# A change to a kernel

A Trainium2 kernel in raw Bass. Each change is traced through the code before it is run; then its result is given, and at the end why.

## The inputs

From the reference program:

~~~python
D_MODEL = 1024
BATCH = 1
SEQ = 128
DEPTH = 1
DEC_BATCH = 1
DEC_SEQ = 512
PAST_LEN = 128
GRID_W = 64
NA_HEADS = 8
NA_HEAD_DIM = 64
NA_WIDTH = NA_HEADS * NA_HEAD_DIM
NA_KH = 8
NA_KW = 16
NA_QB = 16
NA_KB = NA_QB + NA_KW
NA_SCALE = NA_HEAD_DIM ** -0.5
Q_BLOCK = 128
M_HEADS = 4
M_DK = 128
M_DV = 128
M_WIDTH = M_HEADS * M_DV
M_CHUNK = 128
M_SCALE = M_DK ** -0.5
M_F_BIAS_LO = 3.0
M_F_BIAS_HI = 6.0
CONV_WIDTH = 512
CONV_K = 3
D_FF = ((8 * D_MODEL // 3 + 255) // 256) * 256
N_BRANCH = 3
N_MOD = 6
EPS = 1e-6
NEG = -1e30
SPLITS = ([NA_WIDTH] * 3
          + [M_HEADS * M_DK, M_HEADS * M_DK, M_WIDTH, M_WIDTH, 2 * M_HEADS, 2 * M_HEADS]
          + [CONV_WIDTH] * 3
          + [N_BRANCH * D_MODEL])
D_IN = sum(SPLITS)
SPLIT_IDX = np.cumsum(SPLITS)[:-1].tolist()
kernel_name = 'hybrid_na_mlstm_conv_diffusion_step'
~~~

The reference program's inputs, by name, type and shape:

~~~text
x_prompt: float32 [1, 128, 1024]
x_sample: float32 [1, 512, 1024]
c: float32 [1, 1024]
cache_k: float32 [1, 1, 8, 128, 64]
cache_v: float32 [1, 1, 8, 128, 64]
state_C: float32 [1, 1, 2, 4, 128, 128]
state_n: float32 [1, 1, 2, 4, 128]
state_m: float32 [1, 1, 2, 4]
c_ctx: float32 [1024]
w_ada: float32 [1, 1024, 6144]
b_ada: float32 [1, 6144]
g_pre_mix: float32 [1, 1024]
g_post_mix: float32 [1, 1024]
g_pre_ffn: float32 [1, 1024]
g_post_ffn: float32 [1, 1024]
w_in: float32 [1, 1024, 8208]
b_gate: float32 [1, 3072]
m_b_i: float32 [1, 2, 4]
m_b_f: float32 [1, 2, 4]
na_rpb: float32 [1, 8, 15, 31]
m_norm_g: float32 [1, 512]
conv_w: float32 [1, 3, 512]
w_br_na: float32 [1, 512, 1024]
w_br_m: float32 [1, 512, 1024]
w_br_cv: float32 [1, 512, 1024]
w_out: float32 [1, 1024, 1024]
w_ffn_gate: float32 [1, 1024, 2816]
w_ffn_up: float32 [1, 1024, 2816]
w_ffn_down: float32 [1, 2816, 1024]
~~~

## The kernel

This version passes the check below. Parts that the changes do not touch are left out, as marked.

~~~python
import concourse.bass as bass
from concourse import mybir
from contextlib import ExitStack
F32 = mybir.dt.float32
F32R = mybir.dt.float32r
ALU = mybir.AluOpType
ACT = mybir.ActivationFunctionType
X = mybir.AxisListType.X
P = 128
D = 1024
KD = D // P
CTX, LAT = 128, 512
T = LAT + CTX
HT = T // 2
TT = T // P
EPS = 1e-6
HEADS, DH = 8, 64
GRID, ROWS = 64, LAT // 64
QB, KB, KW = 16, 32, 16
NQB = GRID // QB
KSTART = [min(max(j * QB - KW // 2, 0), GRID - KB) for j in range(NQB)]
SHIFT = [16 - (j * QB - KSTART[j]) for j in range(NQB)]
BTYPE = [0, 1, 1, 2]
NKEY = ROWS * KB + CTX
MH, DK = 4, 128
CH = LAT // P
RW = 36
FF = 2816
FK = FF // P
UW = 256
BIG = 1e30
ROOM = 212832
NA_SCALE = DH ** -0.5
M_SCALE = DK ** -0.5
C_NAQ, C_NAK, C_NAV, C_MQ, C_MK, C_MV, C_MO, C_MIF = 0, 512, 1024, 1536, 2048, 2560, 3072, 3584
C_CB, C_CC, C_CX, C_GATE = 3600, 4112, 4624, 5136
R_BADA, R_GPM, R_GPF, R_BG, R_MG, R_CW, R_C = 0, 48, 56, 64, 88, 92, 104
NROWS = 120
DOWN_TILES = [2] + [4] * ((FK - 2) // 4)
DOWN_FIRST = [sum(DOWN_TILES[:i]) for i in range(len(DOWN_TILES))]
# ... lines 41 to 76 left out
UNITS = weight_units()
BLOCKS_HELD = 4
FIRST_ADA = 8
def parts_of(n):
    kind, _, kc, w = UNITS[n]
    if n < FIRST_ADA:
        return 0
    return 1 if kind == "mif" else kc * w // 1024
BLOCKS = [(n, p) for n in range(len(UNITS)) for p in range(parts_of(n))]
BLOCK_OF = {np_: b for b, np_ in enumerate(BLOCKS)}
def block_shape(b):
    kind, _, kc, w = UNITS[BLOCKS[b][0]]
    if kind == "br":
        return 4, UW
    if kind in ("v", "mv", "out", "down"):
        return 2, 512
    return KD, P
UNIT_OF = {(k, w): n for n, (k, w, _, _) in enumerate(UNITS)}
NA_UNITS = ([("lat", hp, j) for hp in (0, 1) for j in range(NQB)] + [("ctx", 0, 0)]
            + [("lat", hp, j) for hp in (2, 3) for j in range(NQB)] + [("ctx", 1, 0)])
ML_UNITS = []
# ... lines 98 to 100 left out
for st in range(CH):
# ... lines 102 to 104 left out
def is_ada(b):
    return UNITS[BLOCKS[b][0]][0] == "ada"
def drain_engine(kind, what):
    return "V" if kind in ("cx", "cb", "br", "mif", "ada_col", "ada_pair", "fu", "kout", "out", "down") else "A"
FIRST_DOWN = ([0, 1], [2, 3, 4])
def make_plan():
    plan, groups = [], []
    def group(kind, unit, *what, bank=None):
        g = len(groups)
        groups.append(dict(kind=kind, unit=unit, what=what, eng=drain_engine(kind, what),
                           bank=g % 4 if bank is None else bank))
        plan.append(("group", g))
        return g
    def tiles(n):
        kind = UNITS[n][0]
        for f in range(2 if kind != "mif" else 1):
            for h in range(2):
                yield lambda f=f, h=h: group(kind, n, f, h)
    ahead = [0]
    def use(n, *parts):
        split_to(BLOCK_OF[n, parts[0]] + BLOCKS_HELD)
        for p in parts:
            plan.append(("use", BLOCK_OF[n, p]))
    def split_to(end):
        while ahead[0] < min(end, len(BLOCKS)):
            b = ahead[0]
            ahead[0] += 1
            plan.append(("split", b))
            if is_ada(b):
                while len(pending) >= 2:
                    group("ada_col", pending.pop(0))
                plan.append(("use", b))
                group("ada_row", BLOCKS[b][0])
                pending.append(BLOCKS[b][0])
# ... lines 139 to 167 left out
    def first_rows(i):
        group("ada_row", 2 * i, bank=4)
        group("ada_row", 2 * i + 1, bank=5)
        group("ada_pair", 2 * i + 1, bank=6)
# ... lines 172 to 190 left out
    while UNITS[n][0] != "out":
# ... lines 192 to 220 left out
        if kind == "k":
            if which == 0:
                N = len(NA_UNITS)
# ... lines 224 to 266 left out
    def ff_group(k, i, f, h):
        group(k, UNIT_OF[(k, i)], f, h, bank=(4 if k == "fu" else 0) + 2 * h + f)
# ... lines 269 to 313 left out
FF_FIRST, FF_ROUNDS = 2, FK // 2 - 4
FF_BODY = PLAN[_rounds[FF_FIRST - 1]:_rounds[FF_FIRST]]
PROGRAM = PLAN[:_rounds[FF_FIRST - 1]] + [("ff_loop",)] + PLAN[_rounds[FF_FIRST - 1 + FF_ROUNDS]:]
GROUPS_A_ROUND = 8
DRAINS_A_ROUND = 4
assert BLOCKS_HELD == 4
def drains(eng, g):
    return sum(1 for x in GROUPS[:g + 1] if x["eng"] == eng)
def last_user(bank, g):
    prev = [i for i in range(g) if GROUPS[i]["bank"] == bank]
    return prev[-1] if prev else None
# ... lines 325 to 340 left out
def hi_ready(b):
    return sum(1 for i in range(b + 1) if not is_ada(i))
# ... lines 343 to 364 left out
STORED = list(dict.fromkeys(origin(b) for b in range(len(BLOCKS))))
STORED_AT = {o: i for i, o in enumerate(STORED)}
ADA = [n for n, u in enumerate(UNITS) if u[0] == "ada"]
def ada_slot(n):
    return ADA.index(n) % 2
RELEASE = [release_of(b) for b in range(len(BLOCKS))]
LAST = {}
for _g, _x in enumerate(GROUPS):
    LAST[(_x["kind"], UNITS[_x["unit"]][1] if _x["kind"] not in ("kout",) else 0, _x["what"])] = _g
def gid(kind, which, *what):
    return LAST[(kind, which, what)]
def program(nc, a, out, vline):
    ctx = ExitStack()
    with ctx:
        base = (nc.sbuf_base + 31) // 32 * 32
        ctx.enter_context(nc.sbuf_tensor("whole", [P, ROOM // 4], F32))
        def at(name, shape, offset, dt=F32):
            size = 4
            for n in shape[1:]:
                size *= n
            assert offset + size <= ROOM, name
            return nc.alloc_sbuf_tensor_at(name, shape, dt, offset=base + offset)
        def chain(start, *items):
            got = []
            for name, shape, dt in items:
                got.append(at(name, shape, start, dt))
                size = 4
                for n in shape[1:]:
                    size *= n
                start += (size + 31) // 32 * 32
            return got, start
        (raw, w_hi, w_lo, h_hi, h_lo), R0 = chain(
            0, ("raw", [P, BLOCKS_HELD, 1024], F32), ("w_hi", [P, BLOCKS_HELD, 1024], F32R),
            ("w_lo", [P, BLOCKS_HELD, 1024], F32R),
            ("h_hi", [P, KD, T], F32R), ("h_lo", [P, KD, T], F32R))
        (cst, cols, mod, half_bg, cond, small, adarow, gbias, neghalf), R1 = chain(
            R0, ("cst", [P, 736], F32), ("cols", [P, NROWS], F32), ("mod", [P, 4, KD, 2], F32),
            ("half_bg", [P, 24], F32), ("cond", [P, KD, 32], F32),
            ("small", [P, 64], F32), ("adarow", [P, 2, UW], F32), ("gbias", [RW, 3], F32),
            ("neghalf", [P, 8], F32))
        ident = cst[:, 0:128]
        mask_m = cst[:, 128:384].rearrange("p (d t) -> p d t", d=2)
        mask_na = cst[:, 384:480].rearrange("p (y k) -> p y k", y=3)
        sel = cst[:, 480:736].rearrange("p (c m) -> p c m", c=2)
        (naq, nak, vtok, kct, bm, braw, sx, pt), _e = chain(
            R1, ("naq", [P, 4, T], F32), ("nak", [P, 4, T], F32), ("vtok", [P, 10, 512], F32),
            ("kct", [P, 4, CTX], F32), ("bm", [P, 3, 2, NKEY], F32),
            ("braw", [P, 2, 512], F32), ("sx", [P, 2, 2, NKEY], F32), ("pt", [P, 2, 2, NKEY], F32))
        MQ = ROOM - 10240 * 3 - 10336
        assert _e <= MQ, _e
        (mq, mk, mv, att), _ = chain(
            MQ, ("mq", [P, MH, T], F32), ("mk", [P, MH, T], F32), ("mv", [P, TT, MH, 129], F32),
            ("att", [P, 4, T], F32))
        vst = at("vst", [P, CH, 512], _e - 2 * 6144)
        xt = at("xt", [P, TT, D], R1)
        xnt = at("xnt", [P, KD, T], R1 + 20480)
        junk = at("junk", [P, D], R1 + 40960 + 2048)
        ada0 = at("ada0", [P, FIRST_ADA, KD * UW], ROOM - FIRST_ADA * KD * UW * 4)
        (bo_hi, bo_lo, cl, cout, hsum, mnat, mcols, dec, e_sb, st_sb, kw_sb, tmp_sb, num_sb, merged, gt), _e = chain(
            R1, ("bo_hi", [P, 4, T], F32R), ("bo_lo", [P, 4, T], F32R), ("cl", [P, 8, 129], F32),
            ("cout", [P, 2, 2, 129], F32), ("hsum", [P, TT, 512], F32), ("mnat", [RW, T], F32),
            ("mcols", [P, TT, 4, 8], F32), ("dec", [P, 8, CH], F32), ("e_sb", [P, 2, 2, P], F32),
            ("st_sb", [P, 2, 2, P], F32), ("kw_sb", [P, 2, 2, P], F32), ("tmp_sb", [P, 2, 129], F32),
            ("num_sb", [P, 2, 129], F32), ("merged", [P, KD, T], F32), ("gt", [P, 2, T], F32))
        assert _e <= MQ, (_e, MQ)
        MG = _e - 5120 - 20480
        cu = at("cu", [P, 2, T], MG)
        t1 = at("t1", [P, 2, T], MG + 5120)
        ib = at("ib", [RW, T], R1 + 20480 * 2 + 2048)
        lf = at("lf", [RW, T], R1 + 20480 * 2 + 2048 + 2560)
        st = [at(f"stat{i}", [RW, T], R1 + 2560 * i) for i in range(7)]
        mo = at("mo", [P, MH, T], MQ)
        hmt = at("hmt", [P, MH, T], MQ + 10240)
        g1 = at("g1", [P, 2, D], MQ + 20480)
        bb1 = at("bb1", [P, 2, D], MQ + 20480 + 10336)
        g2 = at("g2", [P, 2, D], R1 + 20480)
        bb2 = at("bb2", [P, 2, D], R1 + 20480 + 8192)
        x1 = at("x1", [P, TT, D], R1)
        (xb, xn, junk2), _e = chain(
            R1 + 20480 + 8192 + 27648, ("xb", [P, 2, D], F32), ("xn", [P, 2, D], F32), ("junk2", [P, D], F32))
        h32 = at("h32", [P, 2, KD, P], _e)
        (ff, sg, y2, yb, yb_junk), _e = chain(
            R1 + 20480 + 8192, ("ff", [P, FK, T], F32), ("sg", [P, 4, HT], F32),
            ("y2", [P, TT, 512], F32), ("yb", [P, 2, 512], F32), ("yb_junk", [P, 512], F32))
        assert _e <= ROOM
        ps = ctx.enter_context(nc.psum_tensor("ps", [P, 8, 512], F32))
        A = [ps[:, 4 + i, :] for i in range(4)]
        def sem(name):
            return ctx.enter_context(nc.semaphore(name))
        def sems(names):
            return [sem(n) for n in names.split()]
        const_in, cols_in, kc_in, gb_in = sems("const_in cols_in kc_in gb_in")
        ada_in = [sem(f"ada_in{i}") for i in range(FIRST_ADA)]
        x_in = [sem(f"x_in{t}") for t in range(TT)]
        raw_in = [sem(f"raw_in{i}") for i in range(BLOCKS_HELD)]
        vc_in, br0_in, br_in, state_in = sems("vc_in br0_in br_in state_in")
        v_out, v_in = sems("v_out v_in")
        bc1_in, bc2_in = sems("bc1_in bc2_in")
        xb_in = sems("xb_in0 xb_in1")
        hi_done, lo_done = sems("hi_done lo_done")
        gemm_done, part_done, first_done, act_drain, dve_drain = sems("gemm_done part_done first_done act_drain dve_drain")
        act_order, dve_order, pool_order = sems("act_order dve_order pool_order")
        cond_zero, cond_rd = sems("cond_zero cond_rd")
        x_sq, x_rstd, x_nrm, x_tr = sems("x_sq x_rstd x_nrm x_tr")
        xt_dve, xt_act = sems("xt_dve xt_act")
        mod_in, h_aff, h_hid, h_lod = sems("mod_in h_aff h_hid h_lod")
        bias_rd, bias_zero, mv_ones = sems("bias_rd bias_zero mv_ones")
        na_sc, na_add, na_max, na_exp, na_prob, na_tr, na_pt, na_pv, na_out = sems(
            "na_sc na_add na_max na_exp na_prob na_tr na_pt na_pv na_out")
        f_neg, f_exp, f_ln, s_exp_in, s_exp, nat_rd, ms_tr, ms_rd, m_fin = sems(
            "f_neg f_exp f_ln s_exp_in s_exp nat_rd ms_tr ms_rd m_fin")
        ml_a, ml_dm, ml_e, ml_kw, ml_st, ml_b, ml_tmp, ml_c, ml_h = sems(
            "ml_a ml_dm ml_e ml_kw ml_st ml_b ml_tmp ml_c ml_h")
        conv_rd, bo_hid, bo_lod, merged_add = sems("conv_rd bo_hid bo_lod merged_add")
        mo_rd, hm_sq, hm_rstd, hm_nrm, hm_tr, hm_out = sems("mo_rd hm_sq hm_rstd hm_nrm hm_tr hm_out")
        mg_hid, mg_lod, y0_sq, y_sq, y_rstd, x1_rd = sems("mg_hid mg_lod y0_sq y_sq y_rstd x1_rd")
        x1_sq, x1_rstd, xn_rd, n2_tr, n2_ev, n2_hid, n2_lod = sems("x1_sq x1_rstd xn_rd n2_tr n2_ev n2_hid n2_lod")
        ffs_hi, ffs_lo, z0_sq, z_sq, z_rstd, fin_rd = sems("ffs_hi ffs_lo z0_sq z_sq z_rstd fin_rd")
        stored, c_out = sem("stored"), sems("c_out0 c_out1")
        block = ctx.enter_context(nc.Block())
        def half(h):
            return slice(h * HT, (h + 1) * HT)
        def tok(t):
            return slice(t * P, (t + 1) * P)
        def wait_release(eng, b, rnd=0):
            kind, value = RELEASE[b]
            eng.wait_ge(dict(gemm=gemm_done, part=part_done, first=first_done)[kind], value + GROUPS_A_ROUND * rnd)
        def wait_lo(eng, b, rnd=0):
            eng.wait_ge(lo_done, hi_ready(b) + BLOCKS_HELD * rnd)
        def block_of(buf, b):
            kc, w = block_shape(b)
            return buf[:, b % BLOCKS_HELD, :].rearrange("p (k w) -> p k w", k=kc)
        def weight(buf, n, k, f=0):
            kind = UNITS[n][0]
            if kind == "br":
                return block_of(buf, BLOCK_OF[n, 0])[:, k, f * P:(f + 1) * P]
            if kind in ("v", "mv", "out", "down"):
                per = block_shape(BLOCK_OF[n, 0])[0]
                return block_of(buf, BLOCK_OF[n, k // per])[:, k % per, :]
            return block_of(buf, BLOCK_OF[n, f])[:, k, :]
        def source(b, rnd=0):
            i = STORED_AT[origin(b)]
            return a["w_blocks"][bass.ds(i + rnd * BLOCKS_HELD, 1), :, :].rearrange("b p w -> p (b w)")
        def row_to_all(name, c0):
            return bass.AP(a[name].tensor, c0, [[0, P], [1, D]])
        def load_bias(eng, landed, hp):
            eng.dma_start(braw[:, :, :], a["rpb"][hp]).then_inc(landed, 16)
        @block.sync
        def _(sp):
            sp.dma_start(cols[:, :], a["cols"]).then_inc(cols_in, 16)
            def load(b, rnd=0):
                if b >= BLOCKS_HELD and is_ada(b - BLOCKS_HELD):
                    wait_release(sp, b - BLOCKS_HELD)
                elif b >= BLOCKS_HELD:
                    wait_lo(sp, b - BLOCKS_HELD, rnd)
                sp.dma_start(raw[:, b % BLOCKS_HELD, :], source(b, rnd)).then_inc(raw_in[b % BLOCKS_HELD], 16)
            def load_x(t):
                if t >= 2:
                    sp.wait_ge(x1_rd, t - 1)
                src = a["x_sample"][0, tok(t), :] if t < CH else a["x_prompt"][0]
                sp.dma_start(xb[:, t % 2, :], src).then_inc(xb_in[t % 2], 16)
            for t in range(TT):
                src = a["x_sample"][0, tok(t), :] if t < CH else a["x_prompt"][0]
                sp.dma_start(xt[:, t, :], src).then_inc(x_in[t], 16)
                if t == 0:
                    sp.dma_start(cst[:, :], a["consts"]).then_inc(const_in, 16)
            for i in range(4):
                for j in (2 * i, 2 * i + 1):
# ... lines 533 to 535 left out
            for step in PROGRAM:
# ... lines 537 to 555 left out
                elif step[0] == "ml" and step[1] == 1 and ML_UNITS[step[2]][0] == CH:
# ... lines 557 to 559 left out
                    sp.dma_start(out["C"][0, 0, dr, 2 * hp:2 * hp + 2].rearrange("h d e -> d h e"),
                                 cout[:, n % 2, :, 0:128]).then_inc(c_out[n % 2], 16)
                    sp.dma_start(out["n"][0, 0, dr, 2 * hp:2 * hp + 2].rearrange("h d -> d h"),
                                 cout[:, n % 2, :, 128], allow_slow_non_contiguous=True).then_inc(c_out[n % 2], 16)
                elif step[0] == "xload":
                    sp.wait_ge(mg_lod, KD)
# ... lines 566 to 574 left out
            sp.wait_ge(m_fin, 1)
            sp.dma_start(out["m"][0, 0, 0, :].rearrange("(h o) -> h o", o=1), small[0:4, 40:41]).then_inc(stored, 16)
            sp.dma_start(out["m"][0, 0, 1, :].rearrange("(h o) -> h o", o=1), small[32:36, 40:41]).then_inc(stored, 16)
            for s in c_out:
                sp.wait_ge(s, 64)
            sp.wait_ge(stored, 16 * (2 + TT + 2))
        @block.gpsimd
        def _(pool):
            seen = [0]
            def link(ins):
                seen[0] += 1
                ins.then_inc(pool_order, 1)
                pool.wait_ge(pool_order, seen[0])
            def rstd(dst, src, width, n):
                link(nc.gpsimd.tensor_scalar(dst, src, 1.0 / n, EPS, ALU.mult, ALU.add))
                return nc.gpsimd.tensor_tensor(dst, dst, neghalf[:, 0:width], ALU.pow)
            link(nc.gpsimd.memset(neghalf[:, :], -0.5))
            nc.gpsimd.memset(cond[:, :, :], 0.0).then_inc(cond_zero, 1)
            pool.dma_start(gbias[:, :], a["gbias"]).then_inc(gb_in, 16)
            for t in range(TT):
                pool.wait_ge(x_sq, t + 1)
                rstd(small[:, 8 + t:9 + t], small[:, t:t + 1], 1, D).then_inc(x_rstd, 1)
            def bias(hp):
                if hp == 0:
# ... lines 599 to 613 left out
            for step in PROGRAM:
# ... lines 615 to 623 left out
                elif step[0] == "vout":
                    for t in range(CH):
                        pool.wait_ge(act_drain, drains("A", gid("v", 0, t)))
                        pool.dma_start(vline[tok(t), :], vst[:, t, :]).then_inc(v_out, 16)
                    pool.wait_ge(v_out, 16 * CH)
                    for j in range(NQB):
# ... lines 630 to 680 left out
        def _(act):
            seen = [0]
            def link(ins):
                seen[0] += 1
                ins.then_inc(act_order, 1)
                act.wait_ge(act_order, seen[0])
            def split_hi(b, rnd=0):
                s = b % BLOCKS_HELD
                act.wait_ge(raw_in[s], 16 * (b // BLOCKS_HELD + 1) + 16 * rnd)
                if b >= BLOCKS_HELD:
                    wait_release(act, b - BLOCKS_HELD, rnd)
                ins = nc.scalar.activation(w_hi[:, s, :], raw[:, s, :], ACT.Copy)
                ins.then_inc(hi_done, 1)
            def branch_hi(src, last_group, ready, k0):
                act.wait_ge(gemm_done, last_group + 1)
                act.wait_ge(*ready)
                for k in range(4):
                    nc.scalar.activation(bo_hi[:, k, :], src[:, k, :], ACT.Copy).then_inc(bo_hid, 1)
            def first_ff_hi(t):
                act.wait_ge(gemm_done, gid("fu", FK // 2 - 1, 1, 0 if t in FIRST_DOWN[0] else 1) + 1)
                act.wait_ge(dve_drain, drains("V", gid("fu", 0, 1, 1)))
                n = DOWN_TILES[0]
                nc.scalar.activation(h_hi[:, 0:n, tok(t)], ff[:, 0:n, tok(t)], ACT.Copy).then_inc(ffs_hi, 1)
            def ff_hi(o):
                kc, k0 = DOWN_TILES[o % 6], DOWN_FIRST[o % 6]
                if o < 2:
                    act.wait_ge(gemm_done, gid("fu", FK // 2 - 1, 1, 1) + 1)
                else:
                    wait_release(act, BLOCK_OF[UNIT_OF[("down", divmod(o - 2, 6))], 0])
                act.wait_ge(dve_drain, drains("V", gid("fu", FK // 2 - 1, 1, 1)))
                o2 = 4 * (o % 2)
                for k, n in ((0, kc // 2), (kc // 2, kc - kc // 2)):
                    nc.scalar.activation(h_hi[:, o2 + k:o2 + k + n, :], ff[:, k0 + k:k0 + k + n, :],
                                         ACT.Copy).then_inc(ffs_hi, 1)
            def drain(g, rnd=0):
                x = GROUPS[g]
# ... lines 717 to 733 left out
                elif kind == "v":
                    t, = x["what"]
                    act.wait_ge(gemm_done, g + 1)
                    dst = vst[:, t, :] if t < CH else vtok[:, 8, :]
                    nc.scalar.activation(dst, ps[:, x["bank"], :], ACT.Copy).then_inc(act_drain, 1)
                elif kind in ("mq", "k", "mk"):
                    dst, sc = dict(mq=(mq, M_SCALE), k=(nak, 1.0), mk=(mk, 1.0))[kind]
                    f, h = x["what"]
                    act.wait_ge(gemm_done, g + 1)
                    nc.scalar.activation(dst[:, 2 * which + f, half(h)], bank, ACT.Copy, scale=sc).then_inc(act_drain, 1)
                elif kind == "mv":
                    t, = x["what"]
                    act.wait_ge(gemm_done, g + 1)
                    nc.scalar.activation(mv[:, t, :, 0:128], ps[:, x["bank"], :].rearrange("p (h d) -> p h d", h=MH),
                                         ACT.Copy).then_inc(act_drain, 1)
                elif kind == "cc":
                    f, h = x["what"]
                    act.wait_ge(gemm_done, g + 1)
                    act.wait_ge(conv_rd, 2 * which)
                    nc.scalar.activation(cu[:, f, half(h)], bank, ACT.Copy).then_inc(act_drain, 1)
                elif kind == "cb":
                    f, h = x["what"]
                    if h == 1:
                        act.wait_ge(dve_drain, drains("V", g))
                        act.wait_ge(ms_rd, 3)
                        nc.scalar.activation(bo_hi[:, 2 * which + f, :], t1[:, f, :], ACT.Copy).then_inc(bo_hid, 1)
                elif kind == "gate":
                    f, h = x["what"]
# ... lines 762 to 767 left out
                    nc.scalar.activation(gt[:, f, half(h)], bank, ACT.Tanh, scale=0.5,
                                         bias=half_bg[:, t:t + 1]).then_inc(act_drain, 1)
                elif kind == "mo":
                    f, h = x["what"]
# ... lines 772 to 774 left out
                elif kind == "ada_row":
                    act.wait_ge(gemm_done, g + 1)
                    nc.scalar.activation(adarow[:, ada_slot(n), 0:UNITS[n][3]], ps[:, x["bank"], 0:UNITS[n][3]],
                                         ACT.Copy).then_inc(act_drain, 1)
                elif kind == "fg":
                    f, h = x["what"]
# ... lines 781 to 799 left out
            for step in PROGRAM:
# ... lines 801 to 810 left out
                elif step[0] == "xsq":
                    t = step[1]
                    act.wait_ge(x_in[t], 16)
                    nc.scalar.activation(junk[:, :], xt[:, t, :], ACT.Square,
                                         accum_out=small[:, t:t + 1]).then_inc(x_sq, 1)
                    act.wait_ge(x_sq, t + 1)
                elif step[0] == "xturn":
                    t = step[1]
                    act.wait_ge(x_tr, 2 * t + 1)
                    nc.scalar.activation(xnt[:, 0:4, tok(t)], ps[:, 2 * (t % 2), :].rearrange("p (k c) -> p k c", k=4),
                                         ACT.Copy).then_inc(xt_act, 1)
                elif step[0] == "down_unit":
                    if step[1] < 11:
# ... lines 824 to 832 left out
                elif step[0] == "hsplit":
                    for k in (2 * step[1], 2 * step[1] + 1):
                        act.wait_ge(h_aff, k + 1)
                        nc.scalar.activation(h_hi[:, k, :], xnt[:, k, :], ACT.Copy).then_inc(h_hid, 1)
                elif step[0] == "na":
                    _, sub, s = step
                    if sub == 0 and s < len(NA_UNITS):
                        lat = NA_UNITS[s][0] == "lat"
                        act.wait_ge(na_max, s + 1)
                        b = s % 2
                        m = 2 if lat else 4
                        w = NKEY if lat else CTX
                        for i in range(m):
                            v = sx[:, b, i, :] if lat else sx[:, b, i // 2, (i % 2) * CTX:(i % 2 + 1) * CTX]
                            ins = nc.scalar.activation(v, v, ACT.Exp, bias=small[:, 16 + i:17 + i],
                                                       accum_out=small[:, 20 + i:21 + i])
                        ins.then_inc(na_exp, 1)
                        act.wait_ge(na_exp, s + 1)
                    if sub == 1 and 0 <= s - 1 < len(NA_UNITS):
                        n = s - 1
                        w = NKEY if NA_UNITS[n][0] == "lat" else 2 * CTX
                        act.wait_ge(na_tr, n + 1)
                        if n >= 2:
                            act.wait_ge(na_pv, n - 1)
                        nc.scalar.activation(pt[:, n % 2, :, 0:w], ps[:, 6:8, 0:w], ACT.Copy).then_inc(na_pt, 1)
                elif step[0] == "mstat":
                    act.wait_ge(f_neg, 1)
                    nc.scalar.activation(st[1][:, :], st[0][:, :], ACT.Exp).then_inc(f_exp, 1)
                    act.wait_ge(f_exp, 1)
                    nc.scalar.activation(st[2][:, :], st[1][:, :], ACT.Ln, bias=1.0).then_inc(f_ln, 1)
                elif step[0] == "mexp":
                    act.wait_ge(s_exp_in, 1)
                    for i in (4, 5, 2):
                        ins = nc.scalar.activation(st[i][:, :], st[i][:, :], ACT.Exp)
                    ins.then_inc(s_exp, 1)
                elif step[0] == "ml":
                    _, sub, n = step
                    ch, dr, hp, first, last = ML_UNITS[n]
                    b = n % 2
                    if sub == 0:
                        act.wait_ge(ml_a, n + 1)
                        if n == 0:
                            act.wait_ge(ms_rd, 3)
                        for i in range(2):
                            r = dr * 4 + 2 * hp + i
                            ins = nc.scalar.activation(kw_sb[:, b, i, :], A[2][:, i * P:(i + 1) * P], ACT.Copy,
                                                       scale=mcols[:, ch, 2, r:r + 1])
                        ins.then_inc(ml_kw, 1)
                        act.wait_ge(ml_dm, n + 1)
                        nc.scalar.activation(e_sb[:, b], e_sb[:, b], ACT.Exp, scale=-1.0).then_inc(ml_e, 1)
                    elif ch < CH:
                        act.wait_ge(ml_b, n + 1)
                        for i in range(2):
                            r = dr * 4 + 2 * hp + i
                            ins = nc.scalar.activation(tmp_sb[:, i, :], A[0][:, i * 129:(i + 1) * 129], ACT.Copy,
                                                       scale=mcols[:, ch, 1, r:r + 1])
                        ins.then_inc(ml_tmp, 1)
                elif step[0] == "out_split":
# ... lines 891 to 893 left out
                    for k in range(k0, k1):
                        nc.scalar.activation(h_hi[:, k, :], merged[:, k, :], ACT.Copy, scale=0.5).then_inc(mg_hid, 1)
                elif step[0] == "down_start":
                    first_ff_hi(step[1])
                elif step[0] == "square2":
                    t = step[1]
                    act.wait_ge(x1_rd, t + 1)
                    nc.scalar.activation(junk2[:, :], x1[:, t, :], ACT.Square,
                                         accum_out=small[:, 8 + t:9 + t]).then_inc(x1_sq, 1)
                    act.wait_ge(x1_sq, t + 1)
                elif step[0] == "scale2":
# ... lines 905 to 908 left out
                    nc.scalar.activation(xn[:, t % 2, :], x1[:, t, :], ACT.Copy,
                                         scale=small[:, 8 + t:9 + t]).then_inc(xn_rd, 1)
                elif step[0] == "split2":
                    t = step[1]
                    for hh in range(2):
                        act.wait_ge(n2_ev, 2 * t + hh + 1)
                        nc.scalar.activation(h_hi[:, 4 * hh:4 * hh + 4, tok(t)], h32[:, t % 2, 4 * hh:4 * hh + 4],
                                             ACT.Copy).then_inc(n2_hid, 1)
        @block.vector
        def _(dve):
            seen = [0]
            def link(ins):
                seen[0] += 1
                ins.then_inc(dve_order, 1)
                dve.wait_ge(dve_order, seen[0])
            def split_low(b, rnd=0):
                dve.wait_ge(hi_done, hi_ready(b) + BLOCKS_HELD * rnd)
                s = b % BLOCKS_HELD
                nc.vector.tensor_tensor(w_lo[:, s, :], raw[:, s, :], w_hi[:, s, :].bitcast(F32),
                                        ALU.subtract).then_inc(lo_done, 1)
            def branch_lo(src, k0):
                for k in range(4):
                    dve.wait_ge(bo_hid, k0 + k + 1)
                    nc.vector.tensor_tensor(bo_lo[:, k, :], src[:, k, :], bo_hi[:, k, :].bitcast(F32),
                                            ALU.subtract).then_inc(bo_lod, 1)
            def ff_lo(o):
                kc, k0 = DOWN_TILES[o % 6], DOWN_FIRST[o % 6]
                o2 = 4 * (o % 2)
                for i, (k, n) in enumerate(((0, kc // 2), (kc // 2, kc - kc // 2))):
                    dve.wait_ge(ffs_hi, TT + 2 * o - 1 + i)
                    nc.vector.tensor_tensor(h_lo[:, o2 + k:o2 + k + n, :], ff[:, k0 + k:k0 + k + n, :],
                                            h_hi[:, o2 + k:o2 + k + n, :].bitcast(F32), ALU.subtract).then_inc(ffs_lo, 1)
            def drain(g, rnd=0):
                x = GROUPS[g]
# ... lines 943 to 971 left out
                elif kind == "cb":
# ... lines 973 to 976 left out
                    if h == 1:
                        k = 2 * which + f
                        dve.wait_ge(bo_hid, k + 1)
                        nc.vector.tensor_tensor(bo_lo[:, k, :], t1[:, f, :], bo_hi[:, k, :].bitcast(F32),
                                                ALU.subtract).then_inc(bo_lod, 1)
                elif kind == "br":
                    f, h = x["what"]
# ... lines 984 to 993 left out
                elif kind == "ada_pair":
# ... lines 995 to 997 left out
                    nc.vector.tensor_tensor(v, full[:, 0:8].rearrange("p (m k c) -> p m k c", m=2, k=2),
                                            bc.unsqueeze(3).to_broadcast([P, 2, 2, 2]), ALU.add).then_inc(dve_drain, 1)
                    dve.wait_ge(dve_drain, drains("V", g))
                    v = mod[:, 0, 2 * i:2 * i + 2, :]
# ... lines 1002 to 1004 left out
                elif kind == "ada_col":
                    m, i = which
                    if m in (2, 5):
# ... lines 1008 to 1014 left out
                        nc.vector.tensor_tensor(v, full[:, 0:2 * P].rearrange("p (c w) -> p c w", c=2),
                                                bb[:, 0:1, cc].to_broadcast([P, 2, P]), ALU.add).then_inc(dve_drain, 1)
                        dve.wait_ge(dve_drain, drains("V", g))
                        link(nc.vector.tensor_tensor(v, v, bb[:, 1:2, cc].to_broadcast([P, 2, P]), ALU.mult))
                    else:
                        v = mod[:, 2 if m == 4 else 3, i, :]
                        bc = cols[:, R_BADA + 8 * m + i:R_BADA + 8 * m + i + 1]
                        nc.vector.tensor_tensor(v, full[:, 0:2], bc.to_broadcast([P, 2]), ALU.add).then_inc(dve_drain, 1)
                        dve.wait_ge(dve_drain, drains("V", g))
                        if m == 4:
# ... lines 1025 to 1037 left out
            for step in PROGRAM:
# ... lines 1039 to 1082 left out
                elif step[0] == "hsplit":
                    for k in (2 * step[1], 2 * step[1] + 1):
                        dve.wait_ge(h_hid, k + 1)
                        nc.vector.tensor_tensor(h_lo[:, k, :], xnt[:, k, :], h_hi[:, k, :].bitcast(F32),
                                                ALU.subtract).then_inc(h_lod, 1)
                elif step[0] == "na":
                    _, sub, s = step
                    if sub == 0:
# ... lines 1091 to 1102 left out
                        if s < len(NA_UNITS):
# ... lines 1104 to 1110 left out
                            if kind == "lat":
# ... lines 1112 to 1116 left out
                                dve.wait_ge(na_add, s + 1)
                                nc.vector.tensor_reduce(small[:, 16:18], sx[:, b], X, ALU.max, negate=True).then_inc(na_max, 1)
                            else:
                                v = sx[:, b, :, 0:256]
                                nc.vector.tensor_copy(v, ps[:, 4:6, 0:256]).then_inc(na_add, 1)
                                dve.wait_ge(na_add, s + 1)
                                nc.vector.tensor_reduce(small[:, 16:20].rearrange("p (a i) -> p a i", a=2),
                                                        v.rearrange("p a (i k) -> p a i k", i=2), X, ALU.max,
                                                        negate=True).then_inc(na_max, 1)
                    if sub == 1 and s < len(NA_UNITS):
                        kind, hp, j = NA_UNITS[s]
# ... lines 1128 to 1154 left out
                elif step[0] == "mstat":
# ... lines 1156 to 1160 left out
                    spans = ((0, LAT), (LAT, T))
                    def turned(dst, src):
                        nc.vector.tensor_copy(dst[0:32, :], src[0:32, :])
                        for lo, hi in spans:
                            ins = nc.vector.tensor_copy(dst[32:RW, lo:hi], src[32:RW, lo:hi][:, ::-1])
                        return ins
# ... lines 1167 to 1171 left out
                    for c in range(TT):
                        ins = nc.vector.tensor_tensor_scan(st[2][:, tok(c)], ones[:, tok(c)], st[1][:, tok(c)], 0.0,
                                                           ALU.mult, ALU.add)
                    link(ins)
                    link(nc.vector.tensor_tensor(st[0][:, :], st[0][:, :], st[2][:, :], ALU.subtract))
                    mcur = m0
                    for c in range(TT):
                        if c == CH:
                            mcur = zero
                        end = (c + 1) * P
                        link(nc.vector.tensor_tensor_scan(st[3][:, tok(c)], st[0][:, tok(c)], st[0][:, tok(c)], mcur,
                                                          ALU.max, ALU.max))
                        nc.vector.tensor_scalar(st[4][:, tok(c)], st[3][:, tok(c)], -1.0, mcur, ALU.mult, ALU.add)
                        nc.vector.tensor_scalar(st[5][:, tok(c)], st[0][:, tok(c)], st[3][:, end - 1:end], None,
                                                ALU.subtract)
                        nxt = small[0:RW, 57 + c:58 + c] if c < CH else small[0:RW, 40:41]
                        ins = nc.vector.tensor_tensor(nxt, st[2][:, end - 1:end], st[3][:, end - 1:end], ALU.add)
                        if c == CH:
                            ins.then_inc(m_fin, 1)
                            dve.wait_ge(m_fin, 1)
                        else:
                            link(ins)
                        mcur = nxt
                    nc.vector.scalar_tensor_tensor(st[2][:, :], st[2][:, :], -1.0, st[3][:, :], ALU.mult,
                                                   ALU.subtract).then_inc(s_exp_in, 1)
                    dve.wait_ge(s_exp_in, 1)
                    dve.wait_ge(stored, 32)
                    turned(ib, st[0])
                    link(turned(mnat, st[3]))
                    dve.wait_ge(s_exp, 1)
                    turned(lf, st[4])
                    turned(st[1], st[5])
                    turned(st[6], st[2]).then_inc(nat_rd, 1)
                elif step[0] == "mcols":
                    for i, c0, c1 in ((0, 0, 3), (1, 3, TT)):
                        dve.wait_ge(ms_tr, c1)
                        src = A[i][:, 0:(c1 - c0) * 4 * RW].rearrange("p (c q r) -> p c q r", q=4, r=RW)
                        nc.vector.tensor_copy(mcols[:, c0:c1, :, 0:4], src[:, :, :, 0:4])
                        nc.vector.tensor_copy(mcols[:, c0:c1, :, 4:8], src[:, :, :, 32:36]).then_inc(ms_rd, 1)
                    dve.wait_ge(ms_tr, TT + 1)
                    nc.vector.tensor_copy(dec[:, :, :], A[2][:, 0:32].rearrange("p (r c) -> p r c", r=8)).then_inc(ms_rd, 1)
                    dve.wait_ge(ms_rd, 3)
                    dve.wait_ge(state_in, 16)
                elif step[0] == "ml":
                    _, sub, n = step
                    ch, dr, hp, first, last = ML_UNITS[n]
                    b = n % 2
                    if sub == 0:
                        dve.wait_ge(ml_a, n + 1)
                        for i in range(2):
                            r = dr * 4 + 2 * hp + i
                            ins = nc.vector.scalar_tensor_tensor(e_sb[:, b, i, :], A[0][:, i * P:(i + 1) * P],
                                                                 mcols[:, ch, 0, r:r + 1], mask_m[:, dr, :],
                                                                 ALU.subtract, ALU.max)
                        ins.then_inc(ml_dm, 1)
                        dve.wait_ge(ml_e, n + 1)
# ... lines 1228 to 1266 left out
                elif step[0] == "hm":
# ... lines 1268 to 1274 left out
                    elif sub == 1:
                        dve.wait_ge(hm_rstd, c + 1)
                        y = hsum[:, c, :].rearrange("p (h d) -> p h d", h=MH)
                        nc.vector.tensor_tensor(y, y, v.unsqueeze(2).to_broadcast([P, MH, 128]), ALU.mult).then_inc(hm_nrm, 1)
                    else:
                        dve.wait_ge(hm_tr, c + 1)
# ... lines 1281 to 1286 left out
                elif step[0] == "out_split":
                    for k in range(step[1], step[2]):
                        dve.wait_ge(mg_hid, k + 1)
                        nc.vector.scalar_tensor_tensor(h_lo[:, k, :], merged[:, k, :], 0.5,
                                                       h_hi[:, k, :].bitcast(F32), ALU.mult,
                                                       ALU.subtract).then_inc(mg_lod, 1)
                elif step[0] == "down_start":
                    t = step[1]
                    dve.wait_ge(ffs_hi, t + 1)
                    n = DOWN_TILES[0]
                    nc.vector.tensor_tensor(h_lo[:, 0:n, tok(t)], ff[:, 0:n, tok(t)],
                                            h_hi[:, 0:n, tok(t)].bitcast(F32), ALU.subtract).then_inc(ffs_lo, 1)
                elif step[0] == "resid":
                    t = step[1]
# ... lines 1301 to 1319 left out
                elif step[0] == "split2":
                    t = step[1]
                    for hh in range(2):
                        kk = slice(4 * hh, 4 * hh + 4)
                        dve.wait_ge(n2_hid, 2 * t + hh + 1)
                        nc.vector.tensor_tensor(h_lo[:, kk, tok(t)], h32[:, t % 2, kk], h_hi[:, kk, tok(t)].bitcast(F32),
                                                ALU.subtract).then_inc(n2_lod, 1)
                elif step[0] == "final":
                    t = step[1]
# ... lines 1329 to 1336 left out
        def _(pe):
            def bank_free(g, rnd=0):
                prev = last_user(GROUPS[g]["bank"], g)
                if prev is not None:
                    e = GROUPS[prev]["eng"]
                    pe.wait_ge(act_drain if e == "A" else dve_drain, drains(e, prev) + DRAINS_A_ROUND * rnd)
            def three(dst, wh, wl, xh, xl, first, last):
                nc.tensor.matmul(dst, wh, xh, start=first, stop=False)
                nc.tensor.matmul(dst, wh, xl, start=False, stop=False)
                return nc.tensor.matmul(dst, wl, xh, start=False, stop=last)
            def block_ready(b, rnd=0):
                if is_ada(b):
                    pe.wait_ge(raw_in[b % BLOCKS_HELD], 16 * (b // BLOCKS_HELD + 1))
                    return
                pe.wait_ge(hi_done, hi_ready(b) + BLOCKS_HELD * rnd)
                wait_lo(pe, b, rnd)
# ... lines 1353 to 1425 left out
            def mv_part(t, j):
                n = UNIT_OF[("mv", 0)]
                g = gid("mv", 0, t)
                if j == 0:
                    bank_free(g)
                for k in (2 * j, 2 * j + 1):
                    ins = three(ps[:, GROUPS[g]["bank"], :], h_hi[:, k, tok(t)], h_lo[:, k, tok(t)],
                                weight(w_hi, n, k), weight(w_lo, n, k), k == 0, k == KD - 1)
                return ins
# ... lines 1435 to 1460 left out
            for step in PROGRAM:
# ... lines 1462 to 1490 left out
                elif step[0] == "na":
# ... lines 1492 to 1537 left out
                    if sub == 1 and 0 <= s - 1 < len(NA_UNITS):
# ... lines 1539 to 1544 left out
                        for i in range(2):
                            for c in range(3 if kind == "lat" else 2):
                                ins = nc.tensor.transpose(A[2 + i][:, c * P:(c + 1) * P],
                                                          sx[:, n % 2, i, c * P:(c + 1) * P], ident)
                        ins.then_inc(na_tr, 1)
                elif step[0] == "mcols":
                    pe.wait_ge(nat_rd, 1)
                    for c in range(TT):
                        for q, src in enumerate((ib, lf, st[1], st[6])):
                            col = (4 * (c % 3) + q) * RW
                            ins = nc.tensor.transpose(A[c // 3][:, col:col + RW], src[:, tok(c)],
                                                      ident[0:RW, 0:RW])
                        ins.then_inc(ms_tr, 1)
                    for dr in range(2):
                        for hd in range(MH):
                            r = dr * 4 + hd
                            sr = dr * 32 + hd
                            e0 = P - 1 if dr == 0 else 0
                            ins = nc.tensor.matmul(A[2][:, r * CH:(r + 1) * CH],
                                                   ident[0:RW, sr:sr + 1].to_broadcast([RW, P]),
                                                   lf[:, e0:e0 + (CH - 1) * P + 1:P], start=True, stop=True)
                    ins.then_inc(ms_tr, 1)
                elif step[0] == "ml":
                    _, sub, n = step
                    ch, dr, hp, first, last = ML_UNITS[n]
                    b = n % 2
                    if sub == 0:
                        pe.wait_ge(ms_rd, 3)
                        if n:
                            pe.wait_ge(ml_c, n)
                        for i in range(2):
                            hd = 2 * hp + i
                            sr = dr * 32 + hd
                            pr = slice(i * P, (i + 1) * P)
                            nc.tensor.matmul(A[0][:, pr], ident[0:RW, sr:sr + 1].to_broadcast([RW, P]),
                                             mnat[:, tok(ch)], start=True, stop=True)
                            nc.tensor.matmul(A[1][:, pr], mk[:, hd, tok(ch)], mq[:, hd, tok(ch)], start=True, stop=True)
                            ins = nc.tensor.transpose(A[2][:, pr], mk[:, hd, tok(ch)], ident)
                        ins.then_inc(ml_a, 1)
                    else:
                        pe.wait_ge(ml_st, n + 1)
                        pe.wait_ge(ml_kw, n + 1)
                        if n == 0:
                            pe.wait_ge(mv_ones, 1)
                            pe.wait_ge(act_drain, drains("A", gid("mv", 0, TT - 1)))
                        for i in range(2):
                            hd = 2 * hp + i
                            r = dr * 4 + hd
                            pr = slice(i * 129, (i + 1) * 129)
                            ins = nc.tensor.matmul(A[3][:, pr], st_sb[:, b, i, :], mv[:, ch, hd, :], start=True, stop=True)
                            if ch < CH:
                                ins = nc.tensor.matmul(A[0][:, pr], mq[:, hd, tok(ch)], cl[:, r, :], start=True, stop=True)
                            if ch == CH or not last:
                                ins = nc.tensor.matmul(A[1][:, pr], kw_sb[:, b, i, :], mv[:, ch, hd, :], start=True, stop=True)
                        ins.then_inc(ml_b, 1)
                elif step[0] == "hm" and step[1] == 2:
                    c = step[2]
                    pe.wait_ge(hm_nrm, c + 1)
                    if c >= 4:
                        pe.wait_ge(hm_out, c - 3)
                    for hd in range(MH):
                        ins = nc.tensor.transpose(A[c % 4][:, hd * P:(hd + 1) * P], hsum[:, c, hd * 128:(hd + 1) * 128],
                                                  ident)
                    ins.then_inc(hm_tr, 1)
# ... lines 1609 to 1631 left out
        lo = np.clip(q - KW // 2, 0, GRID - KW)
# ... lines 1633 to 1637 left out
_PLAIN = ["x_prompt", "x_sample", "b_ada", "g_post_mix", "g_post_ffn"]
_OUTS = dict(yp=(1, CTX, D), ys=(1, LAT, D), k=(1, 1, HEADS, CTX, DH), v=(1, 1, HEADS, CTX, DH),
             C=(1, 1, 2, MH, DK, 128), n=(1, 1, 2, MH, DK), m=(1, 1, 2, MH))
def kernel(**inputs):
# ... lines 1642 to 1685 left out
    a = {n: nc.dram_tensor("in_" + n, v.shape, F32, kind="ExternalInput").ap() for n, v in given.items()}
    vline = nc.dram_tensor("vline", (LAT, 512), F32).ap()
    out = {n: nc.dram_tensor("out_" + n, shape, F32, kind="ExternalOutput").ap() for n, shape in _OUTS.items()}
# ... lines 1689 to 1692 left out
~~~

## The check

Each version is built for the chip and then run in the instruction-level simulator with its race detector on. The run must end, and the outputs must be finite and agree with the reference within bounds. A version can fail by a data race, a semaphore race, a deadlock, NaN or inf, wrong values, a read of memory that it has not written, or a refusal by the build. The simulator fills memory that was never written with NaN and refuses most reads of bytes that still belong to an earlier tile.

## Change 1, to the kernel above

~~~diff
--- before.py
+++ after.py
@@ -397,11 +397,11 @@
             0, ("raw", [P, BLOCKS_HELD, 1024], F32), ("w_hi", [P, BLOCKS_HELD, 1024], F32R),
             ("w_lo", [P, BLOCKS_HELD, 1024], F32R),
             ("h_hi", [P, KD, T], F32R), ("h_lo", [P, KD, T], F32R))
-        (cst, cols, mod, half_bg, cond, small, adarow, gbias, neghalf), R1 = chain(
+        (cst, cols, mod, half_bg, cond, small, adarow, gbias, neghalf, selr), R1 = chain(
             R0, ("cst", [P, 736], F32), ("cols", [P, NROWS], F32), ("mod", [P, 4, KD, 2], F32),
             ("half_bg", [P, 24], F32), ("cond", [P, KD, 32], F32),
             ("small", [P, 64], F32), ("adarow", [P, 2, UW], F32), ("gbias", [RW, 3], F32),
-            ("neghalf", [P, 8], F32))
+            ("neghalf", [P, 8], F32), ("selr", [P, RW], F32R))
         ident = cst[:, 0:128]
         mask_m = cst[:, 128:384].rearrange("p (d t) -> p d t", d=2)
         mask_na = cst[:, 384:480].rearrange("p (y k) -> p y k", y=3)
@@ -422,7 +422,7 @@
         ada0 = at("ada0", [P, FIRST_ADA, KD * UW], ROOM - FIRST_ADA * KD * UW * 4)
         (bo_hi, bo_lo, cl, cout, hsum, mnat, mcols, dec, e_sb, st_sb, kw_sb, tmp_sb, num_sb, merged, gt), _e = chain(
             R1, ("bo_hi", [P, 4, T], F32R), ("bo_lo", [P, 4, T], F32R), ("cl", [P, 8, 129], F32),
-            ("cout", [P, 2, 2, 129], F32), ("hsum", [P, TT, 512], F32), ("mnat", [RW, T], F32),
+            ("cout", [P, 2, 2, 129], F32), ("hsum", [P, TT, 512], F32), ("mnat", [P, T], F32R),
             ("mcols", [P, TT, 4, 8], F32), ("dec", [P, 8, CH], F32), ("e_sb", [P, 2, 2, P], F32),
             ("st_sb", [P, 2, 2, P], F32), ("kw_sb", [P, 2, 2, P], F32), ("tmp_sb", [P, 2, 129], F32),
             ("num_sb", [P, 2, 129], F32), ("merged", [P, KD, T], F32), ("gt", [P, 2, T], F32))
@@ -473,6 +473,7 @@
             "na_sc na_add na_max na_exp na_prob na_tr na_pt na_pv na_out")
         f_neg, f_exp, f_ln, s_exp_in, s_exp, nat_rd, ms_tr, ms_rd, m_fin = sems(
             "f_neg f_exp f_ln s_exp_in s_exp nat_rd ms_tr ms_rd m_fin")
+        sel_rd = sem("sel_rd")
         ml_a, ml_dm, ml_e, ml_kw, ml_st, ml_b, ml_tmp, ml_c, ml_h = sems(
             "ml_a ml_dm ml_e ml_kw ml_st ml_b ml_tmp ml_c ml_h")
         conv_rd, bo_hid, bo_lod, merged_add = sems("conv_rd bo_hid bo_lod merged_add")
@@ -858,6 +859,9 @@
                 elif step[0] == "mstat":
                     act.wait_ge(f_neg, 1)
                     nc.scalar.activation(st[1][:, :], st[0][:, :], ACT.Exp).then_inc(f_exp, 1)
+                    for q in (0, 64):
+                        ins = nc.scalar.activation(selr[q:q + RW, :], ident[q:q + RW, q:q + RW], ACT.Copy)
+                    ins.then_inc(sel_rd, 1)
                     act.wait_ge(f_exp, 1)
                     nc.scalar.activation(st[2][:, :], st[1][:, :], ACT.Ln, bias=1.0).then_inc(f_ln, 1)
                 elif step[0] == "mexp":
@@ -1198,6 +1202,11 @@
                     dve.wait_ge(stored, 32)
                     turned(ib, st[0])
                     link(turned(mnat, st[3]))
+                    nc.vector.tensor_tensor(mnat[64:96, :], st[3][0:32, :], mnat[0:32, :].bitcast(F32), ALU.subtract)
+                    for lo, hi in spans:
+                        ins = nc.vector.tensor_tensor(mnat[96:64 + RW, lo:hi], st[3][32:RW, lo:hi][:, ::-1],
+                                                      mnat[32:RW, lo:hi].bitcast(F32), ALU.subtract)
+                    link(ins)
                     dve.wait_ge(s_exp, 1)
                     turned(lf, st[4])
                     turned(st[1], st[5])
@@ -1570,14 +1579,17 @@
                     b = n % 2
                     if sub == 0:
                         pe.wait_ge(ms_rd, 3)
+                        if n == 0:
+                            pe.wait_ge(sel_rd, 1)
                         if n:
                             pe.wait_ge(ml_c, n)
                         for i in range(2):
                             hd = 2 * hp + i
                             sr = dr * 32 + hd
                             pr = slice(i * P, (i + 1) * P)
-                            nc.tensor.matmul(A[0][:, pr], ident[0:RW, sr:sr + 1].to_broadcast([RW, P]),
-                                             mnat[:, tok(ch)], start=True, stop=True)
+                            for q in (0, 64):
+                                nc.tensor.matmul(A[0][:, pr], selr[q:q + RW, sr:sr + 1].to_broadcast([RW, P]),
+                                                 mnat[q:q + RW, tok(ch)], start=(q == 0), stop=(q == 64))
                             nc.tensor.matmul(A[1][:, pr], mk[:, hd, tok(ch)], mq[:, hd, tok(ch)], start=True, stop=True)
                             ins = nc.tensor.transpose(A[2][:, pr], mk[:, hd, tok(ch)], ident)
                         ins.then_inc(ml_a, 1)
~~~

### Trace

1. The diff, in order.
 - Hunk 1 adds `selr` `[P, 36]` F32R to the second chain, so R1 moves.
 - Hunk 2 turns `mnat` from `[RW, T]` F32 into `[P, T]` F32R.
 - Hunk 3 adds semaphore `sel_rd`.
 - Hunk 4 (ScalarE, `mstat`) copies two identity blocks into `selr` partitions 0..35 and 64..99, then increments `sel_rd`.
 - Hunk 5 (VectorE, `mstat`) writes `st[3]` minus rounded `mnat` into `mnat` partitions 64..99.
 - Hunk 6 (TensorE, `ml` sub 0) waits on `sel_rd` at n = 0 and replaces one fp32 matmul into `A[0]` by two F32R matmuls, q = 0 and q = 64, accumulating.

2. Space. R0 = 3·16384 + 2·20480 = 90112. The second chain was 2944 + 480 + 256 + 96 + 1024 + 256 + 2048 + 32 + 32 = 7168, so R1 was 97280. `selr` takes 144 bytes, padded to 160, so R1 = 97440. MQ = 212832 − 30720 − 10336 = 171776. The attention chain is 68608 bytes and ends at 166048. The branch chain is 20480 + 4128 + 2080 + 10240 + 2560 + 640 + 128 + 3·2048 + 2·1056 + 20480 + 5120 = 74112 and ends at 171552, 224 bytes below MQ. The feed-forward chain ends at R1 + 106496 = 203936, below ROOM. All asserts hold.

3. Does the 160-byte shift create an overlap with tensors placed from ROOM or MQ? `junk` ends at R1 + 47104 = 144544, below `ada0` at 147296. `bm`, `braw` and the score buffers reached into `ada0`'s range before, and still do. `h32` ends at 182432 and crossed the 182016 boundary of `hmt` before too (182272). `yb` ends at 201888, below `bb1` at 202592. `junk2` already reached past MQ, and `yb_junk` already reached past `bb1`'s start. No pair of tensors starts to overlap here.

4. `mnat` now uses partitions 64..99 at R1 + 36928 to R1 + 39488. Which older data is there? That is `vtok` slots 8 and 9, which span all partitions. The old write to partitions 0..35 had the same predecessor, and `dve.wait_ge(stored, 32)` still stands before `turned(ib, ...)`. Instructions reading `vtok` for attention take full-height operands where printed lines show them. The new rows have the same ordering as the old ones.

5. VectorE arithmetic. `turned(mnat, st[3])` writes rows 0..31, then rows 32..35 over columns 0..511 reversed and 512..639 reversed. Its last copy is linked, and the queue is strict FIFO, so the low-part reads see all three writes. The first subtract covers rows 64..95 from `st[3][0:32]` and `mnat[0:32]`. The next ones cover rows 96..99 with `st[3][32:36]` reversed on the same spans. Each has both SBUF inputs starting in one quadrant (0 or 32), so the two-quadrant hang described by the Trainium skill's VectorE page does not apply. Every one of the 36 low rows receives a value.

6. Is `st[3]` still intact? ScalarE's `mexp` exponentiates only `st[4]`, `st[5]`, `st[2]`. `turned(ib, ...)` writes at R1 + 43008, far above `st[6]`'s end at R1 + 17920. Intact. Rows 4..31 must be finite; their producers are in left-out lines, but the old matmul multiplied those same rows by zeros.

7. `selr`. Trip q = 0 copies `ident[0:36, 0:36]`. Trip q = 64 copies `ident[64:100, 64:100]`, also an identity of order 36. With sr = 0..3 or 32..35, column sr selects row q + sr. The matmuls read only written partitions. ScalarE does not name `const_in` in the printed hunk, yet it has waited on `x_tr`, raised by TensorE transposes that use `ident`. The order on constants passes through TensorE, whose own `const_in` wait is among left-out lines.

8. `sel_rd` and readiness. One increment comes from the second copy on ScalarE's FIFO, and one wait for 1 comes before TensorE's first use. Low-part writes precede `nat_rd` on VectorE, TensorE's `mcols` waits for `nat_rd`, and `ms_rd` = 3 follows. No cycle: ScalarE's copies wait only on `f_neg`. `f_exp` keeps its wait.

9. Operand legality. Both operands are F32R, written as F32R by ScalarE or VectorE. A 36-partition operand starting at 64 fits inside partitions 64..127. `A[0][:, pr]` is 128 fp32 columns, within a bank. The selector broadcasts across 128 columns as before. The values are hi + lo with a selector of exactly 1.0, so the sum recovers nearly the full fp32 value.

10. The pair of matmuls. For n = 0, i = 0: q = 0 writes `A[0][:, 0:128]`, bank 4, all four quadrants, `start=True`, with K rows 0..35. Immediately after, q = 64 writes the same bank, same quadrants, same bytes, `start=False`, with K rows 64..99. Does queue order suffice? K = 36 needs two 32-row strips, so the operands occupy row tile 0..63 and row tile 64..127. The TensorE page says row tiles run concurrently, with starts about 4 ns apart. The Trainium skill's PSUM page states that different row tiles may not access one PSUM bank at the same time and that software must separate them; measured, such writes raise `PSUM_COLLISION`. No semaphore lies between the q = 0 and q = 64 matmuls.

11. Does something else separate them? The `ml_c`, `ms_rd` and `sel_rd` waits all precede the loop over i. The `A[1]` matmul and the `A[2]` transpose come after q = 64. For i = 1 the pair recurs on `A[0][:, 128:256]`, still bank 4. A middle trip, n = 8, and the last trip repeat it. The old code had one matmul per i into that bank from row 0, so it never had this pairing. In-order completion is stated for matmuls, but it does not keep two streams from overlapping in the bank. The suspicion stays open. The one escape would be the q = 0 matmul being issued over the full 128 rows, which the printed lines do not show.

12. Weighing. Space, initialisation, rounding, semaphores and the low-part arithmetic all close. What remains is two back-to-back, unseparated accumulating matmuls from row tiles 0 and 64 into bank 4, met first at `ml` n = 0. The forecast is a PSUM bank conflict there, with doubt only over whether the check treats the row tiles as concurrent.

Verdict before the run: it fails with a data race (chance of passing: 42 in 100).

### Result

The version failed with a data race.

~~~text
PsumBankConflict: PSUM bank conflict (core 0): PE WRITE(ps) and the earlier PE WRITE(ps) both use PSUM bank 4, partitions 0-31, and nothing orders them: the earlier instruction is PE instruction #1681 and engine PE is only synchronized with PE instructions through #1656. PSUM collision: two Tensor Engine matmuls from different row tiles (stationary operands at SBUF partitions 0 and 64, tiling mode 64x128) write the same PSUM bank quadrant (partitions 0-127 and 0-127) without ordering. The PE array runs different row tiles of one tiling mode concurrently; on trn2 this is NRT error 1004 (PSUM_COLLISION) at 4 or more fp32 columns per matmul and silently wrong sums at 1-2 columns.
Prior Instruction I-6099 :  PE Matmult wait:S[sel_rd]>=1 out=[dt.float32@ps_set+2048:[[4096, 128], [1, 128]]] in=[dt.float32r@mnat_86_set+512:[[640, 36], [1, 128]], dt.float32r@selr_63_set:[[36, 36], [0, 128]]] start_tensor_calc=True stop_tensor_calc=False tile_size=(64, 128) tile_position=(0, 0) 
Current Instruction I-6100 :  PE Matmult out=[dt.float32@ps_set+2048:[[4096, 128], [1, 128]]] in=[dt.float32r@mnat_86_set+41472:[[640, 36], [1, 128]], dt.float32r@selr_63_set+2304:[[36, 36], [0, 128]]] start_tensor_calc=False stop_tensor_calc=True tile_size=(64, 128) tile_position=(64, 0) 
~~~

## Trying a fix

Steps 10 and 11 already found this fault. I-6099 (q = 0, tile_position (0, 0), the `sel_rd` wait of n = 0) and I-6100 (q = 64, tile_position (64, 0)) both write bank 4 with nothing between them. A repair must supply a completion wait; split operands can then stay where they are.

~~~diff
--- before.py
+++ after.py
@@ -474,5 +474,5 @@
         f_neg, f_exp, f_ln, s_exp_in, s_exp, nat_rd, ms_tr, ms_rd, m_fin = sems(
             "f_neg f_exp f_ln s_exp_in s_exp nat_rd ms_tr ms_rd m_fin")
-        sel_rd = sem("sel_rd")
+        sel_rd, ml_row = sems("sel_rd ml_row")
         ml_a, ml_dm, ml_e, ml_kw, ml_st, ml_b, ml_tmp, ml_c, ml_h = sems(
             "ml_a ml_dm ml_e ml_kw ml_st ml_b ml_tmp ml_c ml_h")
@@ -1590,5 +1590,7 @@
                             for q in (0, 64):
                                 nc.tensor.matmul(A[0][:, pr], selr[q:q + RW, sr:sr + 1].to_broadcast([RW, P]),
-                                                 mnat[q:q + RW, tok(ch)], start=(q == 0), stop=(q == 64))
+                                                 mnat[q:q + RW, tok(ch)], start=(q == 0),
+                                                 stop=(q == 64)).then_inc(ml_row, 1)
+                                pe.wait_ge(ml_row, 4 * n + 2 * i + q // 64 + 1)
                             nc.tensor.matmul(A[1][:, pr], mk[:, hd, tok(ch)], mq[:, hd, tok(ch)], start=True, stop=True)
                             ins = nc.tensor.transpose(A[2][:, pr], mk[:, hd, tok(ch)], ident)
~~~

Each selector matmul raises `ml_row`, and TensorE waits for that count before its next instruction, so both the q = 0 to q = 64 pair and the return to row 0 at i = 1 are ordered. The count is four per unit and holds only if n rises by one from 0, as the `ml_a` and `ml_c` counts also require. One more semaphore is taken. The remaining doubt is a later value error or race that the first stop hid. Chance of passing: 85 in 100.

The patched version passed the check.

The run confirms that ordering the selector matmuls by completion removes the conflict and that the outputs stay within bounds; the patched version was not run on a chip. The fault is cured and the high and low parts are kept. The order is more than needed: after q = 64 at i = 1 any further selector matmul stands behind the next unit's `ml_c` wait, yet TensorE waits. No run tested a version that waits only between q = 0 and q = 64. The try's sentence that a repair must supply a completion wait is too strict: operands that share one row tile, or outputs in different banks that are added afterwards, would also keep two row tiles from writing one bank at the same time.

## Why change 1 failed

The rule comes from the message and the Trainium skill's PSUM page: different row tiles may not write one bank quadrant at the same time, and software must order them. `start=False` sets accumulation, not order. Before the change, one matmul per i from row 0 filled this range. A chip would be harmed: the page gives an error, or silently wrong sums for very narrow outputs; this kernel was not run on a chip.

The trace in hindsight. The forecast was right, and steps 10 and 11 decided it. The result settles the escape left open in step 11, because the message prints the tile size as (64, 128), and step 12's doubt over whether the check treats the row tiles as concurrent. The byte totals recount: R1 97440, ends 166048, 171552 and 203936, gap 224. Step 7's claim that `x_tr` is raised by transposes "that use `ident`" rests on left-out lines, as does the finiteness of rows 4 to 31 in step 6. So does step 4's claim about the attention reads of `vtok`: no printed line shows one. Step 12's place, `ml` n = 0, is confirmed by the `sel_rd` wait. The patched version's pass bears out the steps' view that the space, the initialisation and the low-part arithmetic close.

To carry over. When two matmuls, accumulating or not, have operands that start at different SBUF partitions, work out each one's row tile from its start and row count. If the row tiles differ, both matmuls run in one tiling mode and the output shares a PSUM bank and quadrant, look for a wait or an explicit drain between them, because queue order is not enough.
